# A change to a kernel

A Trainium2 kernel in raw Bass. Each change is traced through the code before it is run; then its result is given, and at the end why.

## The inputs

From the reference program:

~~~python
D_MODEL = 2048
BATCH = 1
SEQ = 256
DEPTH = 1
HEAD_DIM = 128
N_SB_HEADS = 8
N_DSA_HEADS = 8
N_IDX_HEADS = 16
IDX_DIM = 64
ROPE_THETA = 500000.0
ROPE_DIM = HEAD_DIM // 4
IDX_ROPE_DIM = IDX_DIM // 4
MAX_TOPK = 256
D_FF = 5632
CONV_WIDTH = 3
Q_BLOCK = 128
EPS = 1e-6
SB_W = N_SB_HEADS * HEAD_DIM
DSA_W = N_DSA_HEADS * HEAD_DIM
IDX_QW = N_IDX_HEADS * IDX_DIM
IN_SPLITS = (SB_W, SB_W, SB_W, DSA_W, DSA_W, DSA_W, IDX_QW, IDX_DIM, N_IDX_HEADS, D_MODEL, D_MODEL)
IN_COLS = sum(IN_SPLITS)
IN_OFFSETS = tuple(int(v) for v in np.cumsum(IN_SPLITS)[:-1])
kernel_name = "hybrid_stickbreak_dsa_convffn"
_drawn_inputs = setup_inputs
def setup_inputs(seed: int = 0) -> dict:
    key = jax.random.key(seed)
    ks = jax.random.split(key, 13)
    f32 = jnp.float32
    x = jax.random.normal(ks[0], (BATCH, SEQ, D_MODEL), f32)
    positions = jnp.broadcast_to(jnp.arange(SEQ, dtype=jnp.int32), (BATCH, SEQ))
    attn_norm_g = 1.0 + 0.02 * jax.random.normal(ks[1], (D_MODEL,), f32)
    w_in = jax.random.normal(ks[2], (D_MODEL, IN_COLS), f32) * D_MODEL ** -0.5
    q_norm_g = 1.0 + 0.02 * jax.random.normal(ks[3], (HEAD_DIM,), f32)
    k_norm_g = 1.0 + 0.02 * jax.random.normal(ks[4], (HEAD_DIM,), f32)
    w_branch = jax.random.normal(ks[5], (SB_W + DSA_W, D_MODEL), f32) * SB_W ** -0.5
    w_out = jax.random.normal(ks[6], (D_MODEL, D_MODEL), f32) * D_MODEL ** -0.5
    ffn_norm_g = 1.0 + 0.02 * jax.random.normal(ks[7], (D_MODEL,), f32)
    w_up = jax.random.normal(ks[8], (D_MODEL, 2 * D_FF), f32) * D_MODEL ** -0.5
    conv_w = jax.random.normal(ks[9], (CONV_WIDTH, 2 * D_FF), f32) * CONV_WIDTH ** -0.5
    conv_b = 0.01 * jax.random.normal(ks[10], (2 * D_FF,), f32)
    w_down = jax.random.normal(ks[11], (D_FF, D_MODEL), f32) * D_FF ** -0.5
    return {"x": x, "positions": positions, "attn_norm_g": attn_norm_g, "w_in": w_in,
            "q_norm_g": q_norm_g, "k_norm_g": k_norm_g, "w_branch": w_branch, "w_out": w_out,
            "ffn_norm_g": ffn_norm_g, "w_up": w_up, "conv_w": conv_w, "conv_b": conv_b,
            "w_down": w_down}
def setup_inputs(seed=0):
    import zlib
    import numpy as np
    out = dict(_drawn_inputs(seed))
    spreads = {}
    factors = {'attn_norm_g': 3.152, 'q_norm_g': 8.0, 'k_norm_g': 8.0, 'ffn_norm_g': 3.947, 'conv_b': 8.0}
    for name, (base, spread) in spreads.items():
        noise = np.random.default_rng([zlib.crc32(name.encode()), seed]).standard_normal(out[name].shape)
        drawn = base * np.exp(spread * noise) if base else spread * noise
        out[name] = __import__('jax').numpy.asarray(drawn.astype(out[name].dtype))
    for name, factor in factors.items():
        out[name] = (out[name] * factor).astype(out[name].dtype)
    return out
~~~

## The kernel

This version passes the check below. Parts that the changes do not touch are left out, as marked.

~~~python
import math
import numpy as np
import concourse.bass as bass
from concourse import mybir
from contextlib import ExitStack
def hybrid_layer(nc, x, positions, attn_norm_g, w_in, q_norm_g, k_norm_g, w_branch, w_out,
                 ffn_norm_g, w_up, conv_w, conv_b, w_down, out):
    f32 = mybir.dt.float32
    f32r = mybir.dt.float32r
    i32 = mybir.dt.int32
    ACT = mybir.ActivationFunctionType
    ALU = mybir.AluOpType
    AX = mybir.AxisListType
    ds = bass.ds
    P = 128
    S, D = x.shape[1], x.shape[2]
    TH = S // P
    KT = D // P
    HD = 128
    NH = 8
    NI, ID = 16, 64
    FF = w_down.shape[0]
    FT = FF // P
    TOPK = min(256, S // 4)
    EPS = 1e-6
    SCALE = HD ** -0.5
    IDX_SCALE = ID ** -0.5 * NI ** -0.5
    HALF = HD // 4 // 2
    IHALF = ID // 4 // 2
    GRP = 512
    CK = 2
    CPG = KT // CK
    BLOCK = 2 * GRP
    SLOTS = 4
    AHEAD = 3
    NB = 5
    TAIL_AT = 7 * BLOCK
    TAIL = ID + NI
    TAIL_CK = 4
    GATE_AT = TAIL_AT + TAIL
    KEYS = P + S
    C_ROWS = KT // TAIL_CK
    C_HEADS = C_ROWS + NB * 2 * CPG
# ... lines 44 to 49 left out
    for first in (C_ROWS, C_HEADS, C_GATES, C_BRANCH, C_OUT, C_UP, C_DOWN):
        assert first % SLOTS == 0
    NONCAUSAL, TAKEN, MASKED = -1e38, -3e38, -1e30
# ... lines 53 to 58 left out
    with ctx:
        KB = 1024
        ARENA = 206 * KB
        arena = ctx.enter_context(nc.sbuf_tensor("arena", [P, ARENA // 4], f32))
        base = nc.lookup_mloc(arena).addr
        def at(name, shape, offset, dtype=f32):
            assert offset + 4 * int(np.prod(shape)) <= ARENA
            return nc.alloc_sbuf_tensor_at(name, [P, *shape], dtype, offset=base + offset)
# ... lines 67 to 70 left out
        tok = at("tok", [NB, TH, BLOCK], 32 * KB)
# ... lines 72 to 76 left out
        qkT = at("qkT", [2 * NH, 2 * S], 104 * KB)
        oT = at("oT", [2 * NH, 2 * S], 104 * KB, f32r)
# ... lines 79 to 82 left out
        ident = at("ident", [P], 184 * KB)
# ... lines 84 to 89 left out
        wix = at("wix", [TH, NI], A0 + 2688)
# ... lines 91 to 94 left out
        bias = at("bias", [KEYS], A0 + 4096)
# ... lines 96 to 155 left out
        banks = [ctx.enter_context(nc.psum_tensor(f"bank{i}", [P, 512], f32)) for i in range(8)]
        A, B = banks[:4], banks[4:]
# ... lines 158 to 191 left out
        tok_done = sem("tok_done")
# ... lines 193 to 205 left out
        relu_done = sem("relu_done")
# ... lines 207 to 210 left out
        bias_raw = sem("bias_raw")
        bias_done = sem("bias_done")
# ... lines 213 to 222 left out
        qkT_done = sem("qkT_done")
        col_full = sem("col_full")
        part_done = sem("part_done")
        col_done = sem("col_done")
# ... lines 227 to 229 left out
        staged_qk = sem("staged_qk")
# ... lines 231 to 253 left out
        sb_done = sem("sb_done")
# ... lines 255 to 262 left out
        row_done = sem("row_done")
# ... lines 264 to 291 left out
        def wait_full(engine, full, group, count, bank, end):
            if bank < count - 1:
                engine.wait_ge(full, (count - 1) * group + bank + 1)
# ... lines 295 to 297 left out
        def _(sp):
            def load(slot, dst, src):
                sp.dma_start(dst, src).then_inc(w_landed[slot], 16)
            def load_group(c0, w, step, col, n=CPG, width=GRP, per=CK):
                for j in range(n):
                    wait_alone(sp, lo_done, c0 + j - AHEAD + step)
# ... lines 304 to 311 left out
            for c in range(C_ROWS):
# ... lines 313 to 315 left out
            with sp.Fori(0, NB) as b:
                for g in range(2):
                    load_group(C_ROWS + g * CPG, w_in, 2 * CPG * b,
                               2 * BLOCK + (NB - 1) * BLOCK + g * GRP - BLOCK * b)
            with sp.Fori(0, 4) as g:
                load_group(C_HEADS, w_in, CPG * g, GRP * g)
            with sp.Fori(0, 8) as g:
                load_group(C_GATES, w_in, CPG * g, GATE_AT + GRP * g)
            with sp.Fori(0, 4) as g:
                load_group(C_BRANCH, w_branch, CPG * g, GRP * g)
            with sp.Fori(0, 4) as g:
                load_group(C_OUT, w_out, CPG * g, GRP * g)
            with sp.Fori(0, NU) as n:
                for b in range(2):
                    load_group(C_UP + b * CPG, w_up, 2 * CPG * n, b * FF + GRP * n)
            with sp.Fori(0, 2) as m:
# ... lines 332 to 341 left out
        def _(act):
            def split(c0, step=0, slots=1, width=2 * GRP):
                s = c0 % SLOTS
                act.wait_ge(w_landed[s], 16 * (c0 // SLOTS + 1) + 16 * slots * step)
                if c0 >= SLOTS:
                    act.wait_ge(w_used, c0 - SLOTS + 1 + SLOTS * slots * step)
                act.activation(hi[s][:, 0:width], raw[s][:, 0:width], ACT.Copy)\
                    .then_inc(hi_done, 1)
# ... lines 350 to 357 left out
            prime(act, relu_done)
# ... lines 359 to 361 left out
            act.wait_ge(rows_zero, 1)
            act.dma_start(rows_in[0:KT, 0, :], attn_norm_g.rearrange("(t p) -> t p", p=P))\
                .then_inc(small_in, 16)
            act.dma_start(rows_in[0:KT, 1, :], ffn_norm_g.rearrange("(t p) -> t p", p=P))\
                .then_inc(small_in, 16)
            act.wait_ge(warm_set, 1)
            act.activation(warm[:, :], warm[:, :], ACT.Sqrt).then_inc(passed, 1)
            for t in range(TH):
                for half in range(2):
                    act.wait_ge(x_in[2 * t + half], 16)
                    act.activation(junk[:, t, half * BLOCK:(half + 1) * BLOCK],
                                   y[:, t, half * BLOCK:(half + 1) * BLOCK], ACT.Square,
                                   accum_out=ss[:, t, half:half + 1]).then_inc(ss_done, 1)
            act.wait_ge(params_T, 1)
            act.activation(params[:, :], B[3][:, 0:2 * KT + 8 * FT], ACT.Copy)\
                .then_inc(params_done, 1)
            norm_rstd(0)
            act.wait_ge(rstd_done, 1)
            act.activation(xn[:, 1, 0:GRP], y[:, 1, 0:GRP], ACT.Copy, scale=rstd2[:, 1:2])\
                .then_inc(xn_done, 1)
            split(0, width=TAIL_CK * TAIL)
            act.wait_ge(params_done, 1)
# ... lines 384 to 393 stand in the diff
                .then_inc(tailT_half, 1)
            act.wait_ge(angle_done, 1)
            act.activation(trig[:, :, :, :], ang[:, :, :, :], ACT.Sin).then_inc(sin_done, 1)
            def rows_body(b, index):
                for g in range(2):
                    for j in range(CPG):
                        split(C_ROWS + AHEAD + g * CPG + j, b, 2 * CPG // SLOTS)
                        if not index:
                            if (g, j) == (0, 3):
                                act.wait_ge(tail_full, 1)
                                act.activation(tail[:, :, :], B[1][:, 0:TH * TAIL]
                                               .rearrange("p (t c) -> p t c", t=TH),
                                               ACT.Copy).then_inc(tok_done, TH)
                            if (g, j) == (1, 4):
                                act.wait_ge(kixT_full, 1)
                                act.wait_ge(ikT_zero, 1)
                                for h in range(2):
                                    rows = slice(h * ID, (h + 1) * ID)
                                    act.activation(ikT[rows, h, :], B[0][rows, 0:S], ACT.Copy)\
                                        .then_inc(ikT_done, 1)
                            continue
                        if g == 0 and j == 5:
# ... lines 416 to 418 left out
                        if g == 1 and j in (1, 5):
# ... lines 420 to 422 left out
                            act.activation(relu[pair][:, :, 0:P],
                                           at0[:, 0:2 * P].rearrange("p (h k) -> p h k", h=2),
                                           ACT.Relu).then_inc(relu_done, 1)
                            act.wait_ge(sc_full, 4 * (b - 1) + 2 * pair + 2)
                            act.activation(relu[pair][:, :, P:KEYS],
                                           at1[:, :].rearrange("p (h k) -> p h k", h=2),
                                           ACT.Relu).then_inc(relu_done, 1)
                    for t in range(TH):
                        wait_full(act, tok_full, 2 * b + g, TH, t,
                                  C_ROWS + CPG * (g + 1) + 2 * CPG * b)
                        act.activation(tok[:, ds(NB - 1 - b, 1), t, g * GRP:(g + 1) * GRP],
                                       A[2 * g + t][:, :].unsqueeze(1), ACT.Copy)\
                            .then_inc(tok_done, 1)
            rows_body(0, False)
            with act.Fori(1, NB) as b:
# ... lines 438 to 442 left out
            def heads_body(qk, half):
                i = 2 * qk + half
                for j in range(CPG):
                    split(C_HEADS + AHEAD + j, i, CPG // SLOTS)
# ... lines 447 to 454 left out
                column_halves(col_full, part_done, A, part, i, C_HEADS + CPG + CPG * i)
                for r in range(2):
                    act.wait_ge(qn_T, 2 * i + r + 1)
                    act.activation(qkT[:, ds(NH + 2 * i, 2), r * S:(r + 1) * S],
                                   B[r][:, :].rearrange("p (h s) -> p h s", h=2),
                                   ACT.Copy).then_inc(qkT_done, 1)
            act.wait_ge(tok_done, 2 + 4 * NB)
            with act.Fori(0, 2) as qk:
                with act.Fori(0, 2) as half:
                    heads_body(qk, half)
            def gates_body(h):
                for j in range(CPG):
                    split(C_GATES + AHEAD + j, h, CPG // SLOTS)
                    if j == 1:
# ... lines 469 to 474 left out
                        act.activation(soft[:, :], soft[:, :], ACT.Ln, bias=1.0)\
                            .then_inc(ln_done, 1)
                    if j == 2:
                        act.wait_ge(ntop_done, h + 1)
                        for t, (k0, k1) in enumerate(((0, P), (P, KEYS))):
                            act.activation(prob[:, k0:k1], logit[:, k0:k1], ACT.Exp,
                                           bias=ntop[:, t:t + 1], scale=SCALE,
# ... lines 482 to 490 left out
                column_halves(col_full, part_done, A, part, 4 + h, C_GATES + CPG + CPG * h)
                for full, done, bank, at_head in ((sb_full, sb_hi, B[2], h),
                                                  (ds_full, ds_hi, B[3], NH + h)):
# ... lines 494 to 496 left out
            with act.Fori(0, NH) as h:
# ... lines 498 to 502 left out
            def branch_body(n, before):
                for j in range(CPG):
                    split(C_BRANCH + AHEAD + j, n, CPG // SLOTS)
                    if before and j < 4:
                        merged_hi(n - 1, j)
                    if j in (4, 5):
                        for ct in (2 * j - 8, 2 * j - 7):
                            column_halves(col_full, part_done, A, part, 12 + n,
# ... lines 511 to 523 left out
            with act.Fori(1, 4) as n:
                branch_body(n, True)
            def out_body(m, first):
                for g in range(2):
                    for j in range(CPG):
                        split(C_OUT + AHEAD + g * CPG + j, m, 2 * CPG // SLOTS)
# ... lines 530 to 535 left out
                    for t in range(TH):
                        act.wait_ge(row_done, 4 * m + 2 * g + t + 1)
# ... lines 538 to 543 left out
            def gate_half(n, ct):
                wait_full(act, col_full, 16 + n, 4, ct, C_UP + CPG + 2 * CPG * n)
                act.activation(u[0][ct][:, 2:S + 2], A[ct][:, S:2 * S], ACT.Copy)\
# ... lines 547 to 551 left out
            def gate_silu(n, ct):
                e = 4 * n + ct
                act.wait_ge(gate_w0, e + 1)
                act.activation(silu[ct][:, :], conv[0][ct % 2][:, :], ACT.Silu,
                               bias=params[:, ds(2 * KT + 3 * 2 * FT + e, 1)])\
# ... lines 557 to 574 left out
            def up_body(n, before):
                for j in range(2 * CPG):
                    split(C_UP + AHEAD + j, n, 2 * CPG // SLOTS)
# ... lines 578 to 589 left out
            with act.Fori(1, NU) as n:
                up_body(n, True)
            LAST = 3 * SLOTS
            for j in range(LAST):
                split(C_DOWN + AHEAD + j)
                up_step(NU, j)
            left = 2 * FT - AHEAD - LAST
            with act.Fori(0, left // SLOTS) as r:
                for j in range(SLOTS):
                    split(C_DOWN + AHEAD + LAST + j, r)
            for j in range(left - left % SLOTS, left):
                split(C_DOWN + AHEAD + LAST + j)
        @block.vector
        def _(dve):
            def split(c0, step=0, slots=1, width=2 * GRP):
                s = c0 % SLOTS
                dve.wait_ge(hi_done, c0 + 1 + SLOTS * slots * step)
                dve.tensor_tensor(lo[s][:, 0:width], raw[s][:, 0:width],
                                  hi[s][:, 0:width].bitcast(f32), ALU.subtract)\
                    .then_inc(lo_done, 1)
# ... lines 610 to 630 left out
            prime(dve, score_add, taken_done, sb_done, ds_done)
# ... lines 632 to 641 left out
                    then(dve.tensor_scalar(ang[:, q, t, :], freq[:, :], pos_f[:, t:t + 1], None,
                                           ALU.mult))
            for q in range(2):
                then(dve.tensor_scalar(turn[:, q, :, :], ang[:, q, :, :], 1.0 / (2 * math.pi),
                                       0.25 * q, ALU.mult, ALU.add))
            then(dve.tensor_scalar(turn[:, :, :, :], turn[:, :, :, :], ROUND, None, ALU.add))
            then(dve.tensor_scalar(turn[:, :, :, :], turn[:, :, :, :], -ROUND, None, ALU.add))
            def flat(t):
                return t[:, :, :, :].rearrange("p a b c -> p (a b c)")
            for piece in (TWO_PI_A, TWO_PI_B, TWO_PI_C):
                then(dve.scalar_tensor_tensor(flat(ang), flat(turn), -piece, flat(ang),
                                              ALU.mult, ALU.add))
            then(dve.tensor_scalar(ang[:, 1, :, :], ang[:, 1, :, :], math.pi / 2, None, ALU.add))
            dve.tensor_scalar(flat(ang), flat(ang), SIN_MAX, -SIN_MAX, ALU.min, ALU.max)\
                .then_inc(angle_done, 1)
            dve.wait_ge(const_sel, 2)
            mean_squares(0, 2)
            dve.wait_ge(rstd_done, 1)
            norm_piece(0, [0])
            dve.wait_ge(params_done, 1)
            split(0, width=TAIL_CK * TAIL)
            for c in range(C_ROWS):
# ... lines 664 to 673 stand in the diff
                .then_inc(tailT_done, 1)
            def tables():
                dve.wait_ge(sin_done, 1)
                for r in range(4):
                    for e in range(2):
                        dve.tensor_copy(cos_d[:, r, e * HALF:(e + 1) * HALF], trig[:, 1, r % 2, :])\
                            .then_inc(cos_set, 1)
                        dve.tensor_scalar(sin_d[:, r, e * HALF:(e + 1) * HALF], trig[:, 0, r % 2, :],
                                          (-1.0, 1.0)[e], None, ALU.mult).then_inc(cos_set, 1)
                for e in range(2):
                    dve.tensor_copy(cos_i[:, :, e * IHALF:(e + 1) * IHALF], trig[:, 1, :, 0:HALF:2])\
                        .then_inc(cos_set, 1)
                    dve.tensor_scalar(sin_i[:, :, e * IHALF:(e + 1) * IHALF], trig[:, 0, :, 0:HALF:2],
                                      (-1.0, 1.0)[e], None, ALU.mult).then_inc(cos_set, 1)
            halves = ((0, 0, P), (1, P, KEYS))
            def rows_body(b, index):
                for g in range(2):
                    for j in range(CPG):
                        split(C_ROWS + AHEAD + g * CPG + j, b, 2 * CPG // SLOTS)
                        if not index and (g, j) == (0, 0):
                            tables()
                        if not index and (g, j) == (0, 4):
                            dve.wait_ge(tok_done, TH)
                            dve.tensor_scalar(wix[:, :, :], tail[:, :, ID:TAIL], IDX_SCALE, None,
                                              ALU.mult).then_inc(wix_done, 1)
                        if index and g == 1 and j in (2, 6):
                            pair = j // 4
                            for h in range(2):
                                for t, k0, k1 in halves:
                                    k = 2 * pair + h
                                    dve.wait_ge(relu_done, 1 + 4 * (b - 1) + 2 * pair + t + 1)
# ... lines 705 to 712 left out
            with dve.Fori(1, NB) as b:
                rows_body(b, True)
            def column_sums(ready, done, bank, halves_, count, dst, tiles=range(4)):
                for ct in tiles:
                    dve.wait_ge(ready, count + ct + 1)
# ... lines 718 to 728 left out
            def heads_body(qk, half):
                i = 2 * qk + half
                for j in range(CPG):
                    split(C_HEADS + AHEAD + j, i, CPG // SLOTS)
# ... lines 733 to 752 left out
                column_sums(part_done, col_done, A, part, 4 * i,
                            lambda ct: qkT[:, ds(4 * half + ct, 1), ds(S * qk, S)])
            dve.wait_ge(score_masked, 1)
            with dve.Fori(0, 2) as qk:
                with dve.Fori(0, 2) as half:
                    heads_body(qk, half)
            dve.wait_ge(taken_done, 1 + 2 * TOPK // 8)
            dve.tensor_scalar(bias[:, :], scores[:, :], (NONCAUSAL + TAKEN) / 2, MASKED,
                              ALU.is_gt, ALU.mult).then_inc(bias_raw, 1)
            def gates_body(h):
                for j in range(CPG):
                    split(C_GATES + AHEAD + j, h, CPG // SLOTS)
                    if j == 1:
                        dve.wait_ge(logit_full, h + 1)
                        dve.wait_ge(bias_done, 1)
                        dve.tensor_tensor(logit[:, :], B[1][:, 0:KEYS], bias[:, :], ALU.add)\
# ... lines 769 to 783 left out
                column_sums(part_done, col_done, A, part, 16 + 4 * h,
                            lambda ct: gates[:, ds(4 * h + ct, 1), :])
                for ready, done, bank, at_head in ((sb_hi, sb_done, B[2], h),
                                                   (ds_hi, ds_done, B[3], NH + h)):
# ... lines 788 to 791 left out
            with dve.Fori(0, NH) as h:
# ... lines 793 to 799 left out
            def branch_body(n, before):
                for j in range(CPG):
                    split(C_BRANCH + AHEAD + j, n, CPG // SLOTS)
# ... lines 803 to 806 left out
                    if j in (4, 5):
                        column_sums(part_done, col_done, A, part, 48 + 4 * n,
# ... lines 809 to 813 left out
            with dve.Fori(1, 4) as n:
                branch_body(n, True)
            def out_body(m, first):
                for g in range(2):
                    for j in range(CPG):
                        split(C_OUT + AHEAD + g * CPG + j, m, 2 * CPG // SLOTS)
# ... lines 820 to 828 left out
                    for t in range(TH):
# ... lines 830 to 832 left out
                        dve.tensor_tensor(cols, A[2 * g + t][:, :], cols, ALU.add)\
                            .then_inc(row_done, 1)
# ... lines 835 to 837 left out
            def u_sum(b, n, ct):
                ready, full_at, done = ((part_done, 64, col_done), (bpart_done, 16, bcol_done))[b]
                dve.wait_ge(ready, full_at + 4 * n + ct + 1)
                dve.tensor_tensor(u[b][ct][:, 2:S + 2], (A, B)[b][ct][:, 0:S],
# ... lines 842 to 869 left out
            def up_body(n, before):
                for j in range(2 * CPG):
                    split(C_UP + AHEAD + j, n, 2 * CPG // SLOTS)
# ... lines 873 to 876 left out
                    elif j == 2:
                        dve.wait_ge(rstd_done, 2)
                        for t in range(TH):
                            dve.tensor_scalar(diag[:, t, :], ident[:, :], rstd2[:, t:t + 1], None,
# ... lines 881 to 886 left out
            with dve.Fori(1, NU) as n:
                up_body(n, True)
            LAST = 3 * SLOTS
            for j in range(LAST):
                split(C_DOWN + AHEAD + j)
                up_step(NU, j)
            def add_rows(m):
                for t in range(TH):
                    for g in range(2):
                        cols = y[:, t, m * BLOCK + g * GRP:m * BLOCK + (g + 1) * GRP]
                        wait_full(dve, down_full, m, 4, 2 * t + g, C_DOWN + FT * (m + 1))
                        dve.tensor_tensor(cols, A[2 * t + g][:, :], cols, ALU.add)\
                            .then_inc(out_ready, 1)
            first = C_DOWN + AHEAD + LAST
            with dve.Fori(0, (FT - LAST) // SLOTS) as r:
                for j in range(SLOTS):
                    split(first + j, r)
            add_rows(0)
            second = first + FT - LAST
            left = FT - AHEAD
            with dve.Fori(0, left // SLOTS) as r:
                for j in range(SLOTS):
                    split(second + j, r)
            for j in range(left - left % SLOTS, left):
                split(second + j)
            add_rows(1)
        @block.gpsimd
        def _(pool):
            pool.memset(rows_in[:, :, :], 0.0).then_inc(rows_zero, 1)
            pool.memset(ident[:, :], 0.0).then_inc(const_set, 1)
# ... lines 917 to 919 left out
            pool.affine_select(out=ident[:, :], in_=ident[:, :], compare_op=ALU.not_equal,
                               fill=1.0, base=0, pattern=[[-1, P]], channel_multiplier=1)\
                .then_inc(const_sel, 1)
            pool.affine_select(out=neg_tri[:, :], in_=neg_tri[:, :], compare_op=ALU.is_ge,
                               fill=0.0, base=0, pattern=[[-1, P]], channel_multiplier=1)\
# ... lines 925 to 941 left out
            def rotate(dst, src, rot, cos, sin, heads, half, sem_mid, count, sem_end):
# ... lines 943 to 950 left out
                pool.wait_ge(sem_mid, count)
                pool.tensor_tensor(dst, rot[:, 0], rot[:, 1], ALU.add).then_inc(sem_end, 1)
            pool.wait_ge(tok_done, TH)
            pool.wait_ge(cos_set, 20)
            for e in range(2):
                pool.tensor_copy(k_ix[:, :, e, 2 * IHALF:ID], tail[:, :, 2 * IHALF:ID])\
                    .then_inc(kix_a, 1)
            rotate(k_ix[:, :, :, 0:2 * IHALF],
                   lambda a, b: tail[:, :, a:b].unsqueeze(2).to_broadcast([P, TH, 2, b - a]),
                   rot_k, cos_i, sin_i, 2, IHALF, kix_b, 3, kix_done)
            with pool.Fori(1, NB) as b:
                q4 = tok[:, NB - 1, :, ds(4 * ID * (b - 1), 4 * ID)]\
                    .rearrange("p t (h d) -> p t h d", h=4)
                pool.wait_ge(tok_done, 2 + 4)
                pool.wait_ge(iqT_full, 1 + b - 1)
                for t in range(TH):
                    pool.tensor_copy(iq[:, t, :, 2 * IHALF:ID], q4[:, t, :, 2 * IHALF:ID])\
                        .then_inc(iq_done, 1)
                rotate(iq[:, :, :, 0:2 * IHALF], lambda c0, c1: q4[:, :, :, c0:c1], rot_i, cos_i,
                       sin_i, 4, IHALF, iq_rot, 3 * b, iq_done)
            pool.wait_ge(score_add, 1 + 2 * NI)
            diagonal = lambda t: t[:, :].rearrange("p (b c) -> p b c", b=3)[:, 0:3:2, :]
            pool.affine_select(out=diagonal(scores), in_=diagonal(scores), compare_op=ALU.is_ge,
# ... lines 974 to 980 stand in the diff
                        qn[:, r, :, :], qn[:, r, :, :],
                        qk_gain[:, r // 2:r // 2 + 1, :].to_broadcast([P, 2, HD]),
                        ALU.mult).then_inc(qn_gain, 1)
# ... lines 984 to 993 stand in the diff
                                   sb_scale[:, :].unsqueeze(1).to_broadcast([P, 1, S]),
                                   ALU.mult).then_inc(staged_qk, 1)
                pool.tensor_copy(sb_q[:, :].unsqueeze(1), qkT[:, ds(h, 1), 0:S])\
                    .then_inc(staged_qk, 1)
# ... lines 998 to 1003 stand in the diff
                pool.tensor_copy(ds_v[:, :, :], tok[:, 3, :, ds(HD * h, HD)]).then_inc(staged_v, 1)
                wait_alone(pool, stay_raw, h + 1)
                pool.affine_select(out=diagonal(stay), in_=diagonal(stay), compare_op=ALU.is_gt,
                                   fill=0.0, base=0, pattern=[[0, 2], [1, P]],
                                   channel_multiplier=-1).then_inc(stay_done, 1)
                wait_alone(pool, pinv_done, h + 1)
                for t, (k0, k1) in enumerate(((0, P), (P, KEYS))):
                    pool.tensor_scalar(prob[:, k0:k1], prob[:, k0:k1], pinv[:, t:t + 1], None,
                                       ALU.mult).then_inc(prob_done, 1)
                if more:
                    pool.wait_ge(logit_full, h + 1)
                    stage_sb(h + 1)
                wait_alone(pool, stick_raw, h + 1)
                pool.affine_select(out=diagonal(stick), in_=diagonal(stick), compare_op=ALU.is_gt,
                                   fill=0.0, base=0, pattern=[[0, 2], [1, P]],
                                   channel_multiplier=-1).then_inc(stick_done, 1)
                if more:
# ... lines 1021 to 1028 stand in the diff
            def mix_body(n, last):
                for ct in range(4):
                    pool.wait_ge(sig_done, 8 * n + ct + 1)
                    pool.wait_ge(col_done, 48 + 4 * n + ct + 1)
                    pool.tensor_tensor(br[0][ct][:, :], br[0][ct][:, :], sig[0][ct][:, :],
                                       ALU.mult).then_inc(mix_a, 1)
                if last:
                    pool.wait_ge(sig_done, 32)
                    pool.dma_start(y[:, :, :], x[0, :, :].rearrange("(t p) d -> p t d", p=P))\
                        .then_inc(x_again, 16)
                for ct in range(4):
                    pool.wait_ge(sig_done, 8 * n + 4 + ct + 1)
                    pool.wait_ge(bcol_done, 4 * n + ct + 1)
                    pool.tensor_tensor(br[1][ct][:, :], br[1][ct][:, :], sig[1][ct][:, :],
                                       ALU.mult).then_inc(mix_b, 1)
                    pool.wait_ge(mix_a, 4 * n + ct + 1)
                    pool.wait_ge(mix_b, 4 * n + ct + 1)
                    pool.tensor_tensor(br[0][ct][:, :], br[0][ct][:, :], br[1][ct][:, :],
                                       ALU.add).then_inc(mix_done, 1)
            with pool.Fori(0, 3) as n:
                mix_body(n, False)
            mix_body(3, True)
# ... lines 1051 to 1064 left out
            def gate_tiles(n):
                for ct in range(4):
                    begin(0, n, ct, col_done, 64, gate_w2)
# ... lines 1068 to 1082 left out
            with pool.Fori(2, NU) as n:
# ... lines 1084 to 1087 left out
        def _(pe):
# ... lines 1089 to 1108 left out
            def cols_chunk(c, slot, src, kts, bank, first, last, free, full):
                wh = hi[slot][:, :].rearrange("p (k c) -> p k c", k=CK)
                wl = lo[slot][:, :].rearrange("p (k c) -> p k c", k=CK)
                pe.wait_ge(lo_done, c)
                for ct in range(4):
                    if first and free is not None:
                        free(ct)
                    cs = slice(ct * P, (ct + 1) * P)
                    for j, kt in enumerate(kts):
                        if not (first and j == 0):
                            mm(bank[ct][:, 0:S], wl[:, j, cs], src[:, kt, 0:S], False, False)
                        i = mm(bank[ct][:, :], wh[:, j, cs], src[:, kt, :], first and j == 0,
                               last and j == CK - 1)
                        if first and j == 0:
                            mm(bank[ct][:, 0:S], wl[:, j, cs], src[:, kt, 0:S], False, False)
                    if last and ct < 3:
                        i.then_inc(full, 1)
                i.then_inc(w_used, 1)
            def transposes(k, kts, src):
                for kt in kts:
                    if kt >= 4:
                        pe.wait_ge(xT_lo, k * KT + kt - 3)
                    for t in range(TH):
                        i = pe.transpose(B[kt % 4][:, t * P:(t + 1) * P],
                                         src[:, t, kt * P:(kt + 1) * P], ident[:, :])
                    i.then_inc(xT_full, 1)
            prime(pe, iqT_full, sb_full, ds_full)
            pe.wait_ge(const_sel, 2)
            pe.wait_ge(small_in, 16 * 2)
            pe.wait_ge(conv_in, 16 * 2)
            for r, (n, at_) in enumerate(((KT, 0), (KT, KT), *((2 * FT, 2 * KT + 2 * FT * k)
                                                               for k in range(4)))):
                i = pe.transpose(B[3][:, at_:at_ + n], rows_in[0:n, r, :], ident[0:n, 0:n])
            i.then_inc(params_T, 1)
            pe.wait_ge(params_done, 1)
            pe.wait_ge(xn_done, TH)
            transposes(0, range(TAIL_CK), xn)
            for c in range(C_ROWS):
                if c + 1 < C_ROWS:
                    pe.wait_ge(xn_done, TH * (c + 2))
                    transposes(0, range(TAIL_CK * (c + 1), TAIL_CK * (c + 2)), xn)
                pe.wait_ge(xT_lo, TAIL_CK * (c + 1))
                wh = hi[c][:, 0:TAIL_CK * TAIL].rearrange("p (k c) -> p k c", k=TAIL_CK)
                wl = lo[c][:, 0:TAIL_CK * TAIL].rearrange("p (k c) -> p k c", k=TAIL_CK)
                pe.wait_ge(lo_done, c + 1)
                for j in range(TAIL_CK):
                    kt = TAIL_CK * c + j
                    mm(A[2][0:TAIL, :], wh[:, j, :], hT[:, kt, :], kt == 0, False)
                    i = mm(A[2][0:TAIL, 0:S], wl[:, j, :], hT[:, kt, 0:S], False, kt == KT - 1)
                i.then_inc(w_used, 1)
            def rows_body(b, index):
                for g in range(2):
                    def free(t):
                        if index:
                            pe.wait_ge(tok_done, 2 + 4 * (b - 1) + 2 * g + t + 1)
                    for j in range(CPG):
                        rows_chunk(C_ROWS + g * CPG + j + 1 + 2 * CPG * b, j % SLOTS, hT,
                                   range(CK * j, CK * (j + 1)), GRP,
                                   [(A[2 * g + t], t, 0, GRP) for t in range(TH)], j == 0,
                                   j == CPG - 1, free, tok_full)
                        if not index:
                            if (g, j) == (0, 2):
                                pe.wait_ge(tailT_done, 1)
                                for t in range(TH):
                                    i = pe.transpose(B[1][:, t * TAIL:(t + 1) * TAIL],
                                                     tailT[0:TAIL, t * P:(t + 1) * P],
                                                     ident[0:TAIL, 0:TAIL])
                                i.then_inc(tail_full, 1)
                            if (g, j) == (1, 3):
                                pe.wait_ge(kix_a, 2)
                                pe.wait_ge(kix_done, 1)
                                for t in range(TH):
                                    i = pe.transpose(
                                        B[0][:, t * P:(t + 1) * P],
                                        k_ix[:, t, :, :].rearrange("p e d -> p (e d)"),
                                        ident[:, :])
                                i.then_inc(kixT_full, 1)
                            continue
                        if g == 0 and j == 3:
                            pe.wait_ge(iq_done, 3 * b)
                            pe.wait_ge(relu_done, 1 + 4 * (b - 1))
                            pe.wait_ge(ikT_done, 2)
                            for p2 in range(2):
                                for t in range(TH):
                                    i = pe.transpose(
                                        B[0][:, (2 * p2 + t) * P:(2 * p2 + t + 1) * P],
                                        iq[:, t, 2 * p2:2 * p2 + 2, :]
                                        .rearrange("p h d -> p (h d)"), ident[:, :])
                            i.then_inc(iqT_full, 1)
                        if (g, j) in ((0, 7), (1, 3)):
                            pair = g
                            at0, at1 = (B[1], B[2]) if pair == 0 else (B[3], B[0])
                            pe.wait_ge(iqT_done, b)
                            mm(at0[:, 0:2 * P], iqT[:, pair, 0:P], ikT[:, :, 0:P], True, True)\
                                .then_inc(sc_full, 1)
                            mm(at1[:, :], iqT[:, pair, P:S], ikT[:, :, :], True, True)\
                                .then_inc(sc_full, 1)
# ... lines 1206 to 1223 stand in the diff
                            for h in range(2):
                                for t in range(TH):
                                    k = pe.transpose(
                                        B[r][:, (2 * h + t) * P:(2 * h + t + 1) * P],
                                        qn[:, 2 * r + t, h, :], ident[:, :])
                            k.then_inc(qn_T, 1)
            heads_body(0)
            with pe.Fori(1, 4) as i:
                heads_body(i)
            with pe.Fori(0, NH) as h:
                def free_gate(ct):
                    pe.wait_ge(col_done, 16 + 4 * h - 4 + ct + 1)
                for j in range(CPG):
                    cols_chunk(C_GATES + CPG * h + j + 1, j % SLOTS, hT,
                               range(CK * j, CK * (j + 1)), A, j == 0, j == CPG - 1,
                               free_gate, col_full)
                    if j == 0:
                        pe.wait_ge(staged_qk, 3 * h + 3)
                        mm(B[0][:, 0:S], sb_k[:, 0:P], sb_q[:, :], True, True)
                        mm(B[0][:, S:KEYS], sb_k[:, P:S], sb_q[:, P:S], False, True)\
                            .then_inc(z_full, 1)
                        mm(B[1][:, 0:P], ds_qk[:, 0:P], ds_qk[:, S:S + P], True, True)
                        mm(B[1][:, P:KEYS], ds_qk[:, P:S], ds_qk[:, S:2 * S], True, True)\
                            .then_inc(logit_full, 1)
                    if j == 3:
                        pe.wait_ge(stay_done, h + 1)
                        mm(B[0][:, S:KEYS], neg_tri[:, :], stay[:, S:KEYS], False, True)
                        mm(B[0][:, P:S], neg_one[:, :], stay[:, S:KEYS], False, True)
                        mm(B[0][:, 0:S], neg_tri[:, :], stay[:, 0:S], False, True)\
                            .then_inc(suffix_full, 1)
                    if j == 4:
                        pe.wait_ge(prob_done, 2 * h + 2)
                        pe.wait_ge(ds_done, 1 + h)
                        for k in range(3):
                            i = pe.transpose(B[3][:, k * P:(k + 1) * P],
                                             prob[:, k * P:(k + 1) * P], ident[:, :])
                        i.then_inc(probT_full, 1)
                for bank, v, w, full, ready, done in (
                        (B[2], sb_v, stick, sb_full, stick_done, sb_done),
                        (B[3], ds_v, probT, ds_full, probT_done, None)):
                        pe.wait_ge(ready, h + 1)
                        if done is not None:
                            pe.wait_ge(done, 1 + h)
                        pe.wait_ge(staged_v, 2 * h + 2)
                        mm(bank[:, 0:S], v[:, 0, :], w[:, 0:S], True, True)
                        mm(bank[:, P:S], v[:, 1, :], w[:, S:KEYS], False, True).then_inc(full, 1)
            def branch_body(n):
                first_group = isinstance(n, int)
                def free_sb(ct):
                    pe.wait_ge(col_done, 48 + 4 * n - 4 + ct + 1)
                def free_ds(ct):
                    if not first_group:
# ... lines 1276 to 1282 stand in the diff
                               range(CK * j, CK * (j + 1)), (A, B)[j // 4], j % 4 == 0,
                               j % 4 == 3, (free_sb, free_ds)[j // 4],
                               (col_full, bcol_full)[j // 4])
            branch_body(0)
            with pe.Fori(1, 4) as n:
                branch_body(n)
            for m in range(2):
                for g in range(2):
                    def free_row(t):
                        if m == 0:
                            pe.wait_ge(col_done, 64)
                        else:
                            pe.wait_ge(row_done, 4 * (m - 1) + 2 * g + t + 1)
                    for j in range(CPG):
                        if m == 0 and g == 0:
                            pe.wait_ge(mT_done, CK * (j + 1))
                        rows_chunk(C_OUT + CPG * (2 * m + g) + j + 1, j % SLOTS, mT,
                                   range(CK * j, CK * (j + 1)), GRP,
                                   [(A[2 * g + t], t, 0, GRP) for t in range(TH)], j == 0,
                                   j == CPG - 1, free_row, row_full)
                        if (m, g) != (0, 0) and 1 <= j < 5:
                            pe.wait_ge(row_done, TH * (2 * m + g))
                            pe.wait_ge(bcol_done, 16)
                            transposes(1, [4 * (2 * m + g) - 4 + j - 1], y)
            def up_body(n):
# ... lines 1308 to 1314 stand in the diff
                    if first_pair:
                        pe.wait_ge(rms_done, 1)
                    else:
                        pe.wait_ge(bcol_done, 16 + 4 * n - 4 + ct + 1)
                for b in range(2):
                    for j in range(CPG):
                        if first_pair and b == 0:
                            pe.wait_ge(xT_lo, KT + CK * (j + 1))
                        cols_chunk(C_UP + b * CPG + 2 * CPG * n + j + 1, j % SLOTS, h2T,
                                   range(CK * j, CK * (j + 1)), (A, B)[b], j == 0,
                                   j == CPG - 1, (free_a, free_b)[b],
                                   (col_full, bcol_full)[b])
                        if first_pair and b == 0 and 1 <= j < 5:
                            pe.wait_ge(row_done, 4 * TH)
                            transposes(1, [KT - 4 + j - 1], y)
                        if first_pair and b == 0 and j == 5:
                            pe.wait_ge(diag_done, TH)
                            pe.wait_ge(xT_lo, 2 * KT - 3)
                            for t in range(TH):
                                i = mm(B[0][:, t * P:(t + 1) * P], one[:, :], diag[:, t, :],
                                       True, True)
                            i.then_inc(rms_full, 1)
            up_body(0)
            with pe.Fori(1, NU) as n:
                up_body(n)
            for m in range(2):
                def free_down(o):
                    if m == 0:
                        pe.wait_ge(col_done, 64 + 4 * NU)
                    else:
                        pe.wait_ge(out_ready, 4 * (m - 1) + o + 1)
                for k in range(FT):
                    if m == 0:
                        pe.wait_ge(ffT_done, k + 1)
                    rows_chunk(C_DOWN + FT * m + k + 1, k % SLOTS, ffT, [k], BLOCK,
                               [(A[2 * t + g], t, g * GRP, (g + 1) * GRP)
# ... lines 1351 to 1369 left out
~~~

## The check

Each version is built for the chip and then run in the instruction-level simulator with its race detector on. The run must end, and the outputs must be finite and agree with the reference within bounds. A version can fail by a data race, a semaphore race, a deadlock, NaN or inf, wrong values, a read of memory that it has not written, or a refusal by the build. The simulator fills memory that was never written with NaN and refuses most reads of bytes that still belong to an earlier tile.

## Change 1, to the kernel above

~~~diff
--- before.py
+++ after.py
@@ -384,10 +384,8 @@
             for c in range(C_ROWS):
                 if c + 1 < C_ROWS:
                     split(c + 1, width=TAIL_CK * TAIL)
-                else:
-                    split(c + 1)
                 transposed_hi(hT, 0, 0, range(TAIL_CK * c, TAIL_CK * (c + 1)))
-            for c in range(C_ROWS + 1, C_ROWS + AHEAD):
+            for c in range(C_ROWS, C_ROWS + AHEAD):
                 split(c)
             act.wait_ge(w_used, C_ROWS)
             act.activation(tailT[0:TAIL, :], A[2][0:TAIL, S:2 * S], ACT.Copy)\
@@ -664,10 +662,8 @@
                 if c + 1 < C_ROWS:
                     norm_piece(c + 1, range(TH))
                     split(c + 1, width=TAIL_CK * TAIL)
-                else:
-                    split(c + 1)
                 transposed_lo(hT, 0, 0, range(TAIL_CK * c, TAIL_CK * (c + 1)))
-            for c in range(C_ROWS + 1, C_ROWS + AHEAD):
+            for c in range(C_ROWS, C_ROWS + AHEAD):
                 split(c)
             dve.wait_ge(tailT_half, 1)
             dve.tensor_tensor(tailT[0:TAIL, :], A[2][0:TAIL, 0:S], tailT[0:TAIL, :], ALU.add)\
@@ -974,7 +970,7 @@
                                fill=NONCAUSAL, base=0, pattern=[[0, 2], [-1, P]],
                                channel_multiplier=1).then_inc(score_masked, 1)
             pool.wait_ge(gain_in, 16 * 2)
-            with pool.Fori(0, 4) as i:
+            def gains_body(i):
                 pool.wait_ge(qn_scaled, 4 * i + 4)
                 for r in range(4):
                     pool.tensor_tensor(
@@ -984,10 +980,6 @@
                 pool.wait_ge(qn_gain, 4 * i + 4)
                 rotate(qn[:, :, :, 0:2 * HALF], lambda c0, c1: qn[:, :, :, c0:c1], rot_d, cos_d,
                        sin_d, 2, HALF, qn_rot, 3 * i + 3, qn_done)
-            pool.wait_ge(bias_raw, 1)
-            pool.affine_select(out=diagonal(bias), in_=diagonal(bias), compare_op=ALU.is_ge,
-                               fill=MASKED, base=0, pattern=[[0, 2], [-1, P]],
-                               channel_multiplier=1).then_inc(bias_done, 1)
             pool.wait_ge(scale_set, 2)
             def stage_sb(h):
                 pool.tensor_tensor(sb_k[:, :].unsqueeze(1), qkT[:, ds(h, 1), S:2 * S],
@@ -998,6 +990,17 @@
             def stage_ds(h):
                 pool.tensor_copy(ds_qk[:, :].unsqueeze(1), qkT[:, ds(NH + h, 1), :])\
                     .then_inc(staged_qk, 1)
+            with pool.Fori(0, 3) as i:
+                gains_body(i)
+            pool.wait_ge(col_done, 12)
+            pool.wait_ge(qkT_done, 2)
+            stage_sb(0)
+            stage_ds(0)
+            gains_body(3)
+            pool.wait_ge(bias_raw, 1)
+            pool.affine_select(out=diagonal(bias), in_=diagonal(bias), compare_op=ALU.is_ge,
+                               fill=MASKED, base=0, pattern=[[0, 2], [-1, P]],
+                               channel_multiplier=1).then_inc(bias_done, 1)
             def head_body(h, more):
                 pool.wait_ge(ds_full, 1 + h)
                 pool.tensor_copy(sb_v[:, :, :], tok[:, 0, :, ds(HD * h, HD)]).then_inc(staged_v, 1)
@@ -1021,8 +1024,6 @@
                     stage_ds(h + 1)
             pool.wait_ge(col_done, 16)
             pool.wait_ge(qkT_done, 8)
-            stage_sb(0)
-            stage_ds(0)
             with pool.Fori(0, NH - 1) as h:
                 head_body(h, True)
             head_body(NH - 1, False)
@@ -1206,18 +1207,19 @@
             rows_body(0, False)
             with pe.Fori(1, NB) as b:
                 rows_body(b, True)
-            pe.wait_ge(relu_done, 1 + NI)
             def heads_body(i):
                 def free(ct):
                     pe.wait_ge(col_done, 4 * i - 4 + ct + 1)
                 first_group = isinstance(i, int)
                 def free0(ct):
-                    pe.wait_ge(tok_done, 2 + 4 * NB)
+                    pe.wait_ge(tok_done, 4 * NB + max(0, ct - 1))
                 for j in range(CPG):
                     cols_chunk(C_HEADS + CPG * i + j + 1, j % SLOTS, hT,
                                range(CK * j, CK * (j + 1)), A, j == 0, j == CPG - 1,
                                free0 if first_group else free, col_full)
                     if j == 7:
+                        if first_group:
+                            pe.wait_ge(relu_done, 1 + NI)
                         pe.wait_ge(qn_done, i + 1)
                         pe.wait_ge(qkT_done, 2 * i)
                         for r in range(2):
@@ -1276,7 +1278,7 @@
                         pe.wait_ge(bcol_done, 4 * n - 4 + ct + 1)
                 for j in range(CPG):
                     if first_group and j < 4:
-                        pe.wait_ge(sb_done, 1 + NH)
+                        pe.wait_ge(sb_done, 1 + CK * (j + 1))
                     if first_group and j == 4:
                         pe.wait_ge(ds_done, 1 + NH)
                     cols_chunk(C_BRANCH + CPG * n + j + 1, j % SLOTS, oT,
@@ -1308,7 +1310,7 @@
                 first_pair = isinstance(n, int)
                 def free_a(ct):
                     if first_pair:
-                        pe.wait_ge(row_done, 8)
+                        pe.wait_ge(row_done, 6 + max(0, ct - 1))
                     else:
                         pe.wait_ge(col_done, 64 + 4 * n - 4 + ct + 1)
                 def free_b(ct):
~~~

### Trace

1. The diff, hunk by hunk.
- ACT prologue: `split(4)` moves from before `transposed_hi` at c=3 to after it (raw, `hi`, `hi_done`).
- DVE prologue: the same move around `transposed_lo` (`lo`, `lo_done`).
- Pool: the gain loop becomes `gains_body`, run for 0..2 and then 3. `stage_sb(0)`/`stage_ds(0)` run between them behind `col_done` 12 and `qkT_done` 2. The mask of `bias` follows, and the `scale_set` wait comes earlier.
- The old staging before the head loop goes.
- PE heads: `relu_done` moves to j==7, and `free0` is graded by bank.
- PE branch: `sb_done` is graded by j.
- PE up: `row_done` in `free_a` is graded by bank.

2. Prologue constants: KT=16 and TAIL_CK=4, so C_ROWS=4. Old ACT order: split 1, T0, split 2, T1, split 3, T2, split 4, T3, split 5, split 6. New: T3 precedes split 4, 5, 6. Splits still run 4, 5, 6, so `hi_done` and `lo_done` count the same chunks in the same order.
Does the tail on PE need chunk 4? At c=3 it waits `xT_lo` 16 and `lo_done` 4; chunk 4 would make 5. It does not.
Slot reuse: split(4) waits `w_used` 1, split(5) 2, split(6) 3. These come from PE tail trips 0, 1 and 2. Trip 2 waits `lo_done` 3 and `xT_lo` 12, both issued before split 4 on ACT and DVE.
Trip 3 waits `xT_lo` 16, which T3 on both engines now reaches before any later split. No cycle, and DVE still writes `lo` only after `hi_done`, which follows the `w_used` wait.

3. SP side: `wait_alone(sp, lo_done, c0 + j - AHEAD + step)` asks for lo_done 4 before chunk 7, whose slot 3 last held chunk 3. lo_done 4 means split(3) finished. Chunk 4 reuses slot 0 behind lo_done 1. The later split(4) does not delay any load that split(4) itself needs. The body of `wait_alone` is left out. Closed by the unchanged order of increments.

4. Staging values. `stage_sb(0)` reads `qkT[:, 0, S:2S]` and `qkT[:, 0, 0:S]`. DVE writes `qkT[:, ds(4 * half + ct, 1), ds(S * qk, S)]` with i = 2*qk + half. Head 0's first half is i=0, ct=0, increment 1; its second half is i=2, ct=0, increment 9. `col_done` 12 covers all of i=0..2, so both are present.
`stage_ds(0)` reads `qkT[:, NH, :]`. ACT writes `qkT[:, ds(NH + 2 * i, 2), r * S:(r + 1) * S]`, so at i=0 two writes fill heads NH and NH+1 completely. `qkT_done` 2 covers them.

5. Concurrent writers: while Pool stages, i=3 on DVE writes heads 4..7 (second half) and ACT may write NH+4 and NH+5. Neither touches 0 or NH. `oT` aliases `qkT`, but its writes follow PE's use of the staged copies for that head: `sb_full` at h=0 comes after the PE's `staged_qk` 3. No race there.

6. Does the `col_done` 12 wait deadlock Pool? It needs i=2 on DVE. PE body 2 emits all its columns in `cols_chunk` at j=7 before `pe.wait_ge(qn_done, i + 1)`. PE reaches body 2 after bodies 0 and 1, which need `qn_done` 1 and 2. Pool has completed trips 0, 1 and 2 before it waits, so `qn_done` 3 is also on its way.
ACT's `column_halves` comes before its wait on `qn_T`; ACT body 1 needs `qn_T` 4, which needs `qn_done` 2. DVE's `column_sums` then gives 12. Pool goes on to `gains_body(3)`, which waits `qn_scaled` 16 from DVE body 3. PE body 3 waits `qn_done` 4 only after its columns. `bias_raw` comes from DVE after all bodies, and Pool waits for it after trip 3. No printed cycle; DVE lines 733 to 752 are left out.

7. Counts: `gains_body(3)` with the integer 3 waits 16, 16 and rot count 12, as trip 3 did. `staged_qk` still reaches 3 for head 0 (two in `stage_sb`, one in `stage_ds`), and PE asks `3 * h + 3`. `stage_sb` and `stage_ds` are now defined before their first call. Operands stay SBUF on Pool, which the Trainium skill's PSUM page requires, since GpSimd cannot reach PSUM.

8. Could `sb_k`, `sb_q` or `ds_qk` share bytes with a buffer live in heads body 3, such as `qn` or the rotation scratch? Their addresses lie in left-out lines, as does the producer of `scale_set`. The printed code shows no overlap. This stays an unresolved risk.

9. `free0`: values are 20, 20, 21, 22 for ct 0..3, with NB=5. The tail gives `tok_done` 2; block b=4 adds to 19, 20, 21, 22 for A[0], A[1], A[2], A[3], since the bank is `A[2 * g + t]`. Each bank's wait is at or above its own evacuation, all on ACT's one FIFO. A[0] is over-protected by one. Bank-granular, as the Trainium skill's PSUM page demands.

10. `relu_done` 17 formerly preceded all of heads. What on PE writes B before j==7? `cols_chunk` writes A only. Transposes write B[r], r=0,1, right after the new wait. `first_group` is true for `heads_body(0)`, so the wait is emitted there, and later bodies follow on the same queue. B[2] and B[3] are first written in gates. ACT's four relu increments per index block times four, plus the prime, give 17, issued inside rows block 4; ACT needs no heads chunk used by PE for that. Closed.

11. Branch: chunk j reads `oT` tiles 2j, 2j+1. For j=0..3 the waits are 3, 5, 7, 9. `sb_done` is primed to 1 and gains one per head, so heads 2j and 2j+1 are complete at 1+2(j+1). DVE waits `sb_hi` first, so ACT's half is covered. Banks A are guarded by `free_sb` values 45..48, the last gate sums. B is first written at j=4, after `sb_done` 9 (B[2]) and the `ds_done` 9 wait (B[3]); B[0] and B[1] were read before `stick_done` and `prob_done`, for which PE already waited in head 7.

12. Up: waits are 6, 6, 7, 8. Row increments for m=1 are 5, 6, 7, 8 for A[0]..A[3]. Every bank is covered. `transposes(1, ...)` at j=1 has its own `row_done` 8. The operand h2T is still guarded by `xT_lo` `KT + CK * (j + 1)`. DVE can reach 7 and 8 without chunk C_UP being used: its preceding splits reach C_UP+2 and reuse slots of out chunks, all consumed before PE enters up.

13. Weighing: every relaxed count matches its bank or tile exactly. The riskiest new access is Pool's early staging read of `qkT`, closed by `col_done` 12 covering increment 9 and `qkT_done` 2. The remaining doubt is overlay of the staging buffers and the unseen `scale_set` producer. The forecast is a pass.

Verdict before the run: it passes the check (chance of passing: 82 in 100).

### Result

The version failed with a data race.

~~~text
PsumBankConflict: PSUM bank conflict (core 0): PE WRITE(bank4) and the earlier Activation READ(bank4) both use PSUM bank 4, partitions 0-31, and nothing orders them: the earlier instruction is Activation instruction #223 and engine PE is only synchronized with Activation instructions through #222.
Prior Instruction I-1662 : ACT Activation out=[dt.float32@qkT_57_set:R[Activation_tmp_1660][[8192, 128], [512, 2], [1, 256]]] in=[dt.float32@bank4_set:[[512, 128], [1, 512]], 0, 1, 0] func=ActivationFunctionType.Copy  update:S[qkT_done]++1
Current Instruction I-5653 :  PE Matmult wait:S[staged_qk]>=R[PE_tmp_5650] out=[dt.float32@bank4_set:[[512, 128], [1, 256]]] in=[dt.float32@sb_q_90_set:[[256, 128], [1, 256]], dt.float32@sb_k_91_set:[[256, 128], [1, 128]]] start_tensor_calc=True stop_tensor_calc=True tile_size=(128, 128) tile_position=(0, 0) 
~~~

## Trying a fix

The message sets PE's first score product, `mm(B[0][:, 0:S], sb_k...)` behind `staged_qk`, against ACT's earlier copy from `B[0]` (bank 4) into `qkT`, which increments `qkT_done`. ACT copies `B[0]` and `B[1]` four times, the last pair bringing `qkT_done` to 8. Before the change Pool waited `qkT_done` 8 before `stage_sb(0)`, so `staged_qk` 3 carried that order to PE. Now Pool stages behind `qkT_done` 2, and PE's own last wait, `2 * i` at i=3, asks only 6. Moving `stage_sb(0)` and `stage_ds(0)` set this off. PE must wait for both last copies before it writes `B[0]` or `B[1]`, bank 5 having the same gap. A wait on PE keeps the staging early; raising Pool's count would undo it.

~~~diff
--- before.py
+++ after.py
@@ -1241,4 +1241,5 @@
                                free_gate, col_full)
                     if j == 0:
+                        pe.wait_ge(qkT_done, 8)
                         pe.wait_ge(staged_qk, 3 * h + 3)
                         mm(B[0][:, 0:S], sb_k[:, 0:P], sb_q[:, :], True, True)
~~~

`qkT_done` 8 covers both last copies, so banks 4 and 5 are free. ACT reaches them after splits up to C_GATES+2, which need only heads chunks used, and after `qn_T` 8, which PE issued earlier; no deadlock arises. Eight is the final count, so later heads pass. The remaining risk is an order that `staged_qk` formerly carried from `bias_raw`: a softmax or stick buffer in left-out lines may share bytes with `scores`. That holds the chance below certainty. Chance of passing: 82 in 100.

The patched version passed the check.

The run confirms that `qkT_done` 8 cures the reported conflict; the patched version was not run on a chip. It gives up only the overlap of head 0's `B[0]` products with the copy of `B[1]`, since 7 frees `B[0]`. "raising Pool's count would undo it" is inexact: `stage_sb(0)` precedes `gains_body(3)`, so a Pool wait for 8 there would deadlock. The feared overlap with `scores` was a guess at left-out lines.

## Why change 1 failed

The rule is from the Trainium skill's PSUM page: a TensorE write and a ScalarE read in one bank and quadrant collide when they run at the same time. Before the change ACT's last copies and PE's first gate products were ordered only through Pool. PE's other waits stop earlier: `free_gate` ends at `col_done` 16, fed by ACT's `column_halves`, and `lo_done` covers a chunk split at j=5. A chip could raise `PSUM_COLLISION` or corrupt the copied heads if the two overlap, and the copy would read scores if the write came first (not run).

The trace in hindsight. Step 7 stopped short at a count that is true in itself: "`staged_qk` still reaches 3 for head 0 (two in `stage_sb`, one in `stage_ds`), and PE asks `3 * h + 3`". It checked the count and assumed that 3 still carried everything it had carried before.

Step 10 came near. It asked who writes B before j==7 and noted that B[2] and B[3] are first written in gates, but never asked which wait protects the next writes of B[0] and B[1]. The printed gates loop of the failing version has no `qkT_done` wait, and ACT's `heads_body` puts the two bank reads after `column_halves`, so `col_done` 16 cannot cover them.

Step 13 looked only at the early read of `qkT`, not at the consumer of `staged_qk`. Its "every relaxed count matches its bank or tile exactly" is false: Pool's wait went from `qkT_done` 8 to 2, which fits the tile it reads but not the banks it had guarded for PE. The graded waits recounted here stand, and the patched version keeps them: 20, 20, 21, 22; 3, 5, 7, 9; and 6, 6, 7, 8.

To carry over. When a producer is moved ahead of a wait, list every consumer of its semaphore and check which other accesses, PSUM bank reads included, that wait had covered for them only through the producer.
